# A change to a kernel

A Trainium2 kernel in raw Bass. Each change is traced through the code before it is run; then its result is given, and at the end why.

## The inputs

From the reference program:

~~~python
D_MODEL = 1024
BATCH = 1
SEQ = 1024
DEPTH = 2
N_MEM = 256
D_MAIN = D_MODEL
N_POOL_GROUPS = 4
POOL_WINDOWS = (2, 4, 8, 16)
POOL_GROUP = D_MAIN // N_POOL_GROUPS
FOX_HEADS = 16
FOX_HEAD_DIM = D_MAIN // FOX_HEADS
MEM_HEADS = 4
MEM_HEAD_DIM = 128
D_MEM = MEM_HEADS * MEM_HEAD_DIM
D_MIX = D_MAIN + D_MEM
D_IN = 2 * D_MIX
N_A = DEPTH // 2
N_B = DEPTH - N_A
Q_BLOCK = 128
ALPHA = (2 * DEPTH) ** 0.25
BETA = (8 * DEPTH) ** -0.25
LN_EPS = 1e-5
DEPTH_2 = 1
MIX_WIDTH = D_MODEL
GMLP_WIDTH = MIX_WIDTH // 2
RWKV_WIDTH = MIX_WIDTH - GMLP_WIDTH
HEAD_DIM = 64
GMLP_HEADS = GMLP_WIDTH // HEAD_DIM
RWKV_HEADS = RWKV_WIDTH // HEAD_DIM
CHUNK = 128
DECAY_LORA = 32
ICLR_LORA = 32
GATE_LORA = 96
RWKV_PROJ = 3 * RWKV_WIDTH + DECAY_LORA + ICLR_LORA + GATE_LORA
IN_WIDTH = 2 * GMLP_WIDTH + RWKV_PROJ
N_GROUPS = 4
EXPERTS_PER_GROUP = 8
N_EXPERTS = N_GROUPS * EXPERTS_PER_GROUP
TOP_K = 2
EXPERT_HIDDEN = 512
MOE_BLOCK = 128
RMS_EPS = 1e-6
GN_EPS = 64e-5
def setup_inputs(seed=0):
    out = dict(first_inputs(seed))
    for name, value in second_inputs(seed + 1).items():
        if name != "x":
            out[name + "_2"] = value
    return out
def setup_inputs(seed=0):
    import zlib
    import numpy as np
    out = dict(_drawn_inputs(seed))
    spreads = {}
    factors = {'mem': 2.888,
     'w_mem_kv': 2.747,
     'pool_scale': 3.359,
     'ada_b_2': 4.137,
     'norm1_g_2': 3.245,
     'gmlp_ln_w_2': 8.0,
     'gmlp_ln_b_2': 8.0,
     'gmlp_bs_2': 3.234,
     'rwkv_w2_2': 8.0,
     'rwkv_k_k_2': 21.809,
     'rwkv_k_a_2': 4.827,
     'rwkv_gn_w_2': 8.0,
     'rwkv_gn_b_2': 39.903,
     'norm2_g_2': 3.248,
     'router_group_b_2': 8.0,
     'router_expert_b_2': 25.15}
    for name, (base, spread) in spreads.items():
        noise = np.random.default_rng([zlib.crc32(name.encode()), seed]).standard_normal(out[name].shape)
        drawn = base * np.exp(spread * noise) if base else spread * noise
        out[name] = __import__('jax').numpy.asarray(drawn.astype(out[name].dtype))
    for name, factor in factors.items():
        out[name] = (out[name] * factor).astype(out[name].dtype)
    return out
~~~

## The kernel

This version passes the check below. Parts that the changes do not touch are left out, as marked.

~~~python
import math
from contextlib import ExitStack
import concourse.bass as bass
from concourse import mybir
F32 = mybir.dt.float32
F32R = mybir.dt.float32r
BF16 = mybir.dt.bfloat16
I32 = mybir.dt.int32
U32 = mybir.dt.uint32
ALU = mybir.AluOpType
ACT = mybir.ActivationFunctionType
X = mybir.AxisListType.X
P = 128
D = 1024
S = 1024
NT = S // P
ND = D // P
# ... lines 18 to 24 left out
N_MEM = 256
NM = N_MEM // P
# ... lines 27 to 37 left out
        self.banks, self.full, self.free = banks, full, free
        self.n, self.at = 0, {}
    def take(self, key):
        self.at[key] = self.n
        self.n += 1
        before = self.n - len(self.banks)
        return self.banks[self.at[key] % len(self.banks)], (before if before > 0 else None)
    def next(self):
        before = self.n + 1 - len(self.banks)
        return self.banks[self.n % len(self.banks)], (before if before > 0 else None)
    def nth(self, key):
        return self.at[key] + 1
# ... lines 50 to 53 left out
        self.sem, self.n = sem, 0
# ... lines 55 to 60 left out
        self.nc, self.ctx = nc, ctx
        self.of_stage = None
    def sem(self, name):
        if self.of_stage is None:
            return self.ctx.enter_context(self.nc.semaphore(name))
        self.of_stage.append(self.nc.alloc_semaphore(name=name))
        return self.of_stage[-1]
# ... lines 68 to 73 left out
    def sb(self, name, shape, dt=F32, ctx=None, **options):
        return (ctx or self.ctx).enter_context(self.nc.sbuf_tensor(name, shape, dt, **options))
# ... lines 76 to 79 left out
    bank, free = ring.next()
# ... lines 81 to 85 left out
        self.nc, self.E = nc, E
        self.hi_set = E.sem(name + "_x_hi_set")
# ... lines 88 to 91 left out
        E = self.E
# ... lines 93 to 95 left out
class SplitProducts:
    def __init__(self, nc, E, name, st, used):
        self.nc, self.E, self.used = nc, E, used
        self.slots = [E.sb(f"{name}_{i}", [P, ND, P], ctx=st) for i in range(2)]
        self.landed = [E.sem(f"{name}_landed{i}") for i in range(2)]
        self.hi, self.lo = ([E.sb(f"{name}_{x}{i}", [P, ND, P], F32R, ctx=st) for i in range(2)] for x in ("hi", "lo"))
        self.hi_set, self.split = E.sem(name + "_hi_set"), E.sem(name + "_split")
        self.ahead = len(E.w0_hi)
    def load(self, sp, n, src):
        if n >= self.ahead + 2:
            sp.wait_ge(self.split, n - self.ahead - 1)
        sp.dma_start(self.slots[n % 2][:], src).then_inc(self.landed[n % 2], 16)
    def split_weights(self, pool, end):
        for n in range(self.ahead, end):
# ... lines 110 to 112 left out
            pool.wait_ge(self.landed[b], 16 * ((n - self.ahead) // 2 + 1))
            self.nc.gpsimd.tensor_copy(self.hi[b][:], self.slots[b][:]).then_inc(self.hi_set, 1)
            pool.wait_ge(self.hi_set, n - self.ahead + 1)
            self.nc.gpsimd.tensor_tensor(self.lo[b][:], self.slots[b][:], self.hi[b][:].bitcast(F32), ALU.subtract).then_inc(self.split, 1)
    def project(self, pe, bank, n, hf):
        E, cols = self.E, slice(hf * HALF, (hf + 1) * HALF)
# ... lines 119 to 128 left out
def stage_constants(nc, E, A):
    with ExitStack() as st:
        mem_rows = E.sb("mem_rows", [P, NM, D], ctx=st)
# ... lines 132 to 138 stand in the diff
        small_landed = E.sem("small_landed")
        const_set = E.sem("const_set")
        groups = [("mem", m, h) for m in range(NM) for h in range(2)]
        groups += [("x", t, h) for t in range(NT) for h in range(2)]
# ... lines 143 to 149 stand in the diff
                sp.dma_start(E.pool_scale[:], A["pool_scale_cols"]).then_inc(small_landed, 16)
# ... lines 151 to 156 left out
            def _(pool):
                nc.gpsimd.memset(E.ident[:], 0.0).then_inc(id_set, 1)
                nc.gpsimd.memset(E.causal[:], 0.0).then_inc(id_set, 1)
                pool.wait_ge(id_set, 2)
                nc.gpsimd.affine_select(out=E.ident[:], in_=E.ident[:], compare_op=ALU.not_equal, fill=1.0, base=0,
                                        pattern=[[-1, P]], channel_multiplier=1).then_inc(id_set, 1)
                nc.gpsimd.affine_select(out=E.causal[:], in_=E.causal[:], compare_op=ALU.is_ge, fill=MASKED, base=0,
                                        pattern=[[-1, P]], channel_multiplier=1).then_inc(id_set, 1)
                for g, w in enumerate(POOL_WINDOWS):
                    nc.gpsimd.iota(E.icount[:, g, :], pattern=[[1, PAD]], base=1, channel_multiplier=0,
                                   allow_small_or_imprecise_dtypes=True).then_inc(const_set, 1)
            @block.tensor
# ... lines 169 to 176 stand in the diff
                        pe.wait_ge(x_landed2, 16)
# ... lines 178 to 180 left out
                    rows = mem_rows if what == "mem" else x_rows
# ... lines 182 to 209 left out
def stage_memory_kv(nc, E, A):
    with ExitStack() as st:
        halves, landed = E.kv_w, E.kv_landed
        ring = Ring(E.banks, E.sem("mkv_full"), E.sem("mkv_free"))
        split = SplitX(nc, E, "kv")
        with nc.Block() as block:
# ... lines 216 to 247 left out
            def _(pool):
                hi_set = E.sem("w0_first_hi_set")
# ... lines 250 to 259 left out
        self.nc, self.E, self.ringA, self.ringD = nc, E, ringA, ringD
# ... lines 261 to 270 left out
        nc, ring = self.nc, self.ringA
# ... lines 272 to 280 left out
        nc, ring = self.nc, self.ringA
# ... lines 282 to 291 left out
        nc, ring = self.nc, self.ringD
# ... lines 293 to 301 left out
        nc, ring = self.nc, self.ringA
# ... lines 303 to 319 left out
        nc, ring = self.nc, self.ringD
# ... lines 321 to 325 left out
        nc, ring = self.nc, self.ringA
# ... lines 327 to 336 left out
        nc, ring = self.nc, self.ringA
# ... lines 338 to 352 left out
        ringA = Ring(E.banks[0:4], E.sem("l0A_full"), E.sem("l0A_free"))
        ringD = Ring(E.banks[4:8], E.sem("l0D_full"), E.sem("l0D_free"))
# ... lines 355 to 359 left out
        order = []
# ... lines 361 to 488 left out
        self.nc, self.E, self.ring, self.rows_set, self.to, self.scale, self.shift = nc, E, ring, rows_set, to, scale, shift
        self.rows = [E.sb(f"{name}_rows{i}", [P, D], ctx=st) for i in range(2)]
# ... lines 491 to 509 left out
        nc, ring = self.nc, self.ring
# ... lines 511 to 518 left out
        nc, ring = self.nc, self.ring
# ... lines 520 to 526 left out
def stage_out(nc, E, A, layer, rows_in, rows_out, modulate=False, whole=NY):
    n = f"{layer}"
    with ExitStack() as st:
# ... lines 530 to 552 left out
        ringD = Ring(E.banks[0:4], E.sem("outD_full" + n), E.sem("outD_free" + n))
        ringA = Ring(E.banks[4:8], E.sem("outA_full" + n), E.sem("outA_free" + n))
        norm = NormTurn(nc, E, "n1", ringA, st, rows_set, E.xT, E.mod[:, ND:2 * ND], E.mod[:, 0:ND]) if modulate else None
        with nc.Block() as block:
            @block.tensor
            def _(pe):
# ... lines 559 to 569 left out
                for t in range(NT):
# ... lines 571 to 577 left out
                    for c, hf in by_chunk if t < NT - 1 else by_half:
# ... lines 579 to 591 left out
                        else:
                            hi, w_hi = y_hi[t % 2][:, c - whole, :], wo_hi[:, c - whole, cols]
# ... lines 594 to 702 left out
class Forget:
    def __init__(self, nc, E, A, ring, room, st):
        self.nc, self.E, self.A, self.ring = nc, E, A, ring
# ... lines 706 to 709 left out
        self.landed, self.stored = E.sem("wf_landed"), E.sem("cum_stored")
# ... lines 711 to 724 left out
        nc, E = self.nc, self.E
# ... lines 726 to 734 left out
    def softplus(self, act):
        nc, e, of = self.nc, self.e, self.set
# ... lines 737 to 742 left out
    def biased(self, dve, link):
        V, ring, of = self.nc.vector, self.ring, self.set
# ... lines 745 to 751 left out
    def sums(self, dve, link):
        V, of = self.nc.vector, self.set
# ... lines 754 to 757 left out
def stage_fox(nc, E, A):
# ... lines 759 to 761 left out
    with ExitStack() as st:
        land = E.sb("w1_land", [P, ND, P], ctx=st)
        w_hi, w_lo = E.w1_hi, E.w1_lo
# ... lines 765 to 775 left out
        ident, causal = (E.sb(f"fox_{x}", [P, P], BF16, ctx=st) for x in ("ident", "causal"))
# ... lines 777 to 794 left out
        of_slot = {}
# ... lines 796 to 818 left out
        def values_of(n):
# ... lines 820 to 826 stand in the diff
                def project(k, d0, d1):
# ... lines 828 to 905 left out
            def _(sp):
                def load_w(m):
                    wait(sp, w_split, m - FIRST)
                    sp.dma_start(land[:], columns(*loads[m])).then_inc(w_landed, 16)
                def load_ncum(hd):
                    if hd >= 2:
                        sp.wait_ge(score_free, 2 * (NT * (hd // 2) - 1) + hd % 2 + 1)
# ... lines 913 to 920 stand in the diff
                        for j in range(2):
                            load_ncum(2 * loads[m][1] + j)
                wo_rows = A["w_out"][1].rearrange("(c p) n -> p c n", p=P)
# ... lines 924 to 932 stand in the diff
                nc.gpsimd.tensor_copy(causal[:], E.causal[:]).then_inc(mask_set, 1)
                for m in range(FIRST, len(loads)):
# ... lines 935 to 937 left out
                    nc.gpsimd.tensor_copy(w_hi[b][:], land[:]).then_inc(w_hi_set, 1)
                    pool.wait_ge(w_hi_set, m - FIRST + 1)
                    nc.gpsimd.tensor_tensor(w_lo[b][:], land[:], w_hi[b][:].bitcast(F32), ALU.subtract).then_inc(w_split, 1)
# ... lines 941 to 1055 left out
def stage_memory_and_gates(nc, E, A, layer):
    n = f"{layer}"
    with ExitStack() as st:
        NW = 4
        with ExitStack() as raw:
            w = E.w1 + [E.sb(f"wm_{i}", [P, ND, P], ctx=raw) for i in range(2, NW)]
        w_lo = E.w1_lo + [E.sb(f"wm_lo{i}", [P, ND, P], F32R, ctx=st) for i in range(2, NW)]
        w_hi = E.w1_hi
        landed = E.w1_landed + [E.sem(f"wm_landed{i}") for i in range(2, NW)]
        w_hi_set, w_split = E.sem("wm_hi_set"), E.sem("wm_split")
        qT = [E.sb(f"mem_qT{i}", [P, S], ctx=st) for i in range(2)]
        ringA = Ring(E.banks[0:4], E.sem("mA_full"), E.sem("mA_free"))
        ringD = Ring(E.banks[4:8], E.sem("mD_full"), E.sem("mD_free"))
        attn = MemoryAttention(nc, E, layer, ringA, ringD, st)
        mod = Modulation(nc, E, A, ringD, st)
# ... lines 1071 to 1075 left out
        order = [("k", h) for h in range(MEM_HEADS)] + [("v", h) for h in range(MEM_HEADS)]
# ... lines 1077 to 1250 left out
HD = 64
NPAIR = RW // P
C = 64
# ... lines 1254 to 1266 left out
        self.nc, self.E, self.A, self.ring = nc, E, A, ring
        self.w = [E.sb(f"ada_{i}", [P, self.HD_, HALF], ctx=st) for i in range(2)]
        self.landed = [E.sem(f"ada_landed{i}") for i in range(2)]
# ... lines 1270 to 1273 left out
        self.rows = [E.sb(f"gate_rows{i}", [P, HALF], ctx=st) for i in range(2)]
# ... lines 1275 to 1278 left out
        A, gain = self.A, self.gain
        for to, src in ((self.c_cols[:], A["c_2_cols"]), (self.b[:], A["ada_b_2_cols"]),
                        (gain[:, 0:ND], A["norm1_g_2_cols"]), (gain[:, ND:2 * ND], A["norm2_g_2_cols"])):
# ... lines 1282 to 1302 left out
        V, to = self.nc.vector, self.sum[g % self.SUMS][:]
# ... lines 1304 to 1321 left out
        nc, E, part = self.nc, self.E, self.sum[g % self.SUMS]
        bank, free = self.ring.take(("ada", g))
# ... lines 1324 to 1331 left out
    def take(self, dve, link, g):
        V, E, ring = self.nc.vector, self.E, self.ring
        dve.wait_ge(ring.full, ring.nth(("ada", g)))
        bank = ring.bank(("ada", g))
        if g in self.GATES:
            i, hf = self.GATES.index(g) // 2, g % 2
            dve.wait_ge(self.b_landed[hf], 16 * (i + 1))
            link(dve, V.tensor_tensor(self.rows[hf][:], bank[:], self.rows[hf][:], ALU.add))
            dve.sem_inc(ring.free, 1)
            dve.sem_inc(self.rows_set, 1)
        else:
            V.tensor_tensor(E.mod[:, 4 * g:4 * g + 4], bank[:, 0:4], self.b[:, 4 * g:4 * g + 4], ALU.add).then_inc(ring.free, 1)
    def gains(self, dve, link):
        V, E, ring = self.nc.vector, self.E, self.ring
# ... lines 1346 to 1349 left out
def stage_rwkv_pairs(nc, E, A):
    with ExitStack() as st:
        NW = 3
# ... lines 1353 to 1373 left out
        full = E.sb("m_full", [P, P], ctx=st)
# ... lines 1375 to 1379 left out
        W = NT * C
        abT, akT, rbT, rkT, Xm, XT, T1 = (E.sb(x, [P, 2, W], ctx=st) for x in ("abT", "akT", "rbT", "rkT", "Xm", "XT", "LX"))
        L = E.sb("L", [P, LEVELS, 2, W], ctx=st)
        aAV, GH = (E.sb(x, [P, 2, NT, 2 * HD], ctx=st) for x in ("aAV", "GH"))
# ... lines 1384 to 1386 left out
        ringA = Ring(E.banks[0:4], E.sem("rwA_full"), E.sem("rwA_free"))
        ringD = Ring(E.banks[4:8], E.sem("rwD_full"), E.sem("rwD_free"))
# ... lines 1389 to 1394 stand in the diff
        win = w_in[:, :, 2 * GW:]
        KIND = "rkv"
        fill = {("small", 0): 1, ("first", 0): 3}
        for c in range(NPAIR):
            fill |= {("X", c): 1, ("ak", c): 1, ("GH", c): 1, ("N", c): 1}
# ... lines 1400 to 1423 left out
        chunks = [(t, slice(q * C, (q + 1) * C)) for t in range(NT) for q in range(2)]
        of = lambda t: slice(t * C, (t + 1) * C)
        other = lambda rows: slice(C - rows.start, P - rows.start)
        with nc.Block() as block:
            @block.tensor
            def _(pe):
                def take(ring, key):
                    bank, free = ring.take(key)
# ... lines 1432 to 1437 stand in the diff
                            bank = take(ringA, ("lora", i, hf))
# ... lines 1439 to 1534 left out
                def tail(c):
# ... lines 1536 to 1546 left out
                    pe.wait_ge(ringA.free, ringA.nth(("GH", c, 1, 1)))
                    heads = [slice(j * HD, (j + 1) * HD) for j in range(2)]
                    halves = [slice(q * C, (q + 1) * C) for q in range(2)]
                    of_tiles = [(q, rows, j, o) for q, rows in enumerate(halves) for j, o in enumerate(heads)]
# ... lines 1551 to 1557 left out
                    for t in range(NT):
                        for q, rows, j, o in of_tiles:
                            nc.tensor.matmul(banks[q][o, of(t)], tok["b"][rows, t, o], GH[rows, j, t, HD:2 * HD], start=True, stop=False)
                        for q, rows, j, o in of_tiles:
                            last = nc.tensor.matmul(banks[q][o, of(t)], tok["k"][rows, t, o], tok["v"][rows, t, o], start=False, stop=True)
# ... lines 1563 to 1574 stand in the diff
                            for j in range(2):
                                cols = slice((t % UNITS) * P + j * HD, (t % UNITS) * P + (j + 1) * HD)
                                for rows in halves:
                                    nc.tensor.matmul(bank[rows, cols], rbT[rows, j, of(t)], GH[rows, j, t, HD:2 * HD], start=True, stop=False)
# ... lines 1579 to 1584 stand in the diff
                for name, *args in script:
# ... lines 1586 to 1588 left out
            def _(sp):
# ... lines 1590 to 1618 left out
                        load(m)
# ... lines 1620 to 1625 stand in the diff
                def tail(c):
                    fill_("GH", c)
                    fill_("N", c)
                    sp.wait_ge(ringD.free, ringD.nth(("Q", c, 1)))
                    sp.wait_ge(ringA.free, ringA.nth(("Yi", c, 1)))
# ... lines 1631 to 1636 stand in the diff
                load_uv(0)
# ... lines 1638 to 1656 left out
                for name, *args in script:
                    if name in steps:
                        steps[name](*args)
                    if name == "fill" and args[0] == "level" and args[1] == NPAIR - 1:
# ... lines 1661 to 1666 stand in the diff
            @block.gpsimd
# ... lines 1668 to 1720 left out
            def _(act):
                def got(key):
# ... lines 1723 to 1728 stand in the diff
                            if i > 0 and hf == 0:
# ... lines 1730 to 1939 left out
                        V.tensor_tensor(chunk(QTs, q), u3(ringD.bank(("Q", c, q))), chunk(r[c % 2][:], q), ALU.add).then_inc(ringD.free, 1)
# ... lines 1941 to 1951 left out
EXPERTS = N_GROUPS * PER_GROUP
TOP_K = 2
EH = 512
ASSIGNED = S * TOP_K
OVER = (ASSIGNED - 1) // P
BLOCKS = EXPERTS + OVER
LOOPED = EXPERTS + 1
def stage_mix(nc, E, A, rows_in, rows_out, normed_out):
    H = GW // HD
    NR = N_GROUPS + EXPERTS
    with ExitStack() as st:
        sb = lambda name, shape, dt=F32: E.sb(name, shape, dt, ctx=st)
# ... lines 1964 to 1971 left out
        STREAMS = ("n", "mt", "uv", "qt", "yi", "v")
        stream = {x: [sb(f"s_{x}{i}", [P, 2 * GW if x == "uv" else 512]) for i in range(2)] for x in STREAMS}
        landed = {x: [E.sem(f"s_{x}_landed{i}") for i in range(2)] for x in STREAMS}
# ... lines 1975 to 1993 left out
        ringA = Ring(E.banks[0:2], E.sem("mixA_full"), E.sem("mixA_free"))
        ringO = Ring(E.banks[2:4], E.sem("mixO_full"), E.sem("mixO_free"))
        ringD = Ring(E.banks[4:8], E.sem("mixD_full"), E.sem("mixD_free"))
# ... lines 1997 to 2003 left out
        with nc.Block() as block:
            @block.tensor
            def _(pe):
                def take(ring, key):
                    bank, free = ring.take(key)
                    wait(pe, ring.free, free)
                    return bank
# ... lines 2011 to 2146 left out
                    sp.wait_ge(sems["rows"], t + 1)
# ... lines 2148 to 2179 left out
            def _(pool):
                pool.wait_ge(w_landed["ws"], 16)
                nc.gpsimd.affine_select(out=ws[:], in_=ws[:], compare_op=ALU.is_ge, fill=0.0, base=0,
                                        pattern=[[0, H], [-1, P]], channel_multiplier=1).then_inc(sems["tril"], 1)
            @block.scalar
            def _(act):
                def got(key):
                    act.wait_ge(ringA.full, ringA.nth(key))
                    return ringA.bank(key)
# ... lines 2189 to 2232 left out
            def _(dve):
# ... lines 2234 to 2238 left out
                def got(key):
                    dve.wait_ge(ringD.full, ringD.nth(key))
                    return ringD.bank(key)
# ... lines 2242 to 2329 left out
                        ins.then_inc(sems["rows"], 1)
# ... lines 2331 to 2344 left out
                for t in range(NT + 5):
# ... lines 2346 to 2367 left out
                    if 5 <= t:
                        V.tensor_tensor(E.logits[:, t - 5, :], got(("r", t - 5))[:, 0:NR], E.rb[:], ALU.add).then_inc(ringD.free, 1)
# ... lines 2370 to 2374 left out
UP_PIECES, DOWN_PIECES = ("g0", "g1", "u0", "u1"), ("d0", "d1")
PIECES = UP_PIECES + DOWN_PIECES
SPLIT_PIECES = ("g0", "g1", "u0", "u1", "d0", "d1")
def stage_experts(nc, E, A, normed, x_rows):
    NR = N_GROUPS + EXPERTS
    with ExitStack() as st:
        sb = lambda name, shape, dt=F32: E.sb(name, shape, dt, ctx=st)
# ... lines 2382 to 2390 left out
        ovexp = sb("ovexp", [P, OVER + 1])
        iota_j = sb("iota_j", [P, P])
        before = sb("before", [P, P])
        token_id = sb("token_id", [P, NT])
        slot, part_i, block_i = (sb(x, [P, NT], I32) for x in ("slot", "part_i", "block_i"))
# ... lines 2396 to 2408 stand in the diff
        x_hi, x_lo = [sb("e_x_hi0", [P, ND, P], F32R), odd[1]], [sb("e_x_lo0", [P, ND, P], F32R), odd[2]]
# ... lines 2410 to 2413 left out
        at_part = [tiles_of(w_hi["d0"][:, k * NT * P:(k + 1) * NT * P], P) for k in range(TOP_K)]
# ... lines 2415 to 2420 left out
        R = {x: E.sem("route_" + x) for x in ("consts", "gsub", "gexp", "ssub", "sexp", "both", "ranks", "places", "table", "idx", "over", "masks", "at_weight", "of_slot", "xm0", "xh0", "xl0", "xm1")}
        two = lambda name: [E.sem(f"{name}{i}") for i in range(2)]
        xg_in, y_out = (two(x) for x in ("xg_landed", "y_stored"))
        landed, hi_set, lo_set = ({x: E.sem(f"{n}_{x}") for x in SPLIT_PIECES} for n in ("landed", "hi_set", "lo_set"))
# ... lines 2425 to 2427 left out
        O = {x: E.sem("over_" + x) for x in steps + ("hi_set", "lo_set", "xg_landed", "y_stored", "through")}
        gate_b, up_b, xT_b, hT_b, down_b, rank_b = E.banks[0], E.banks[1], E.banks[2:4], E.banks[4], E.banks[5:7], E.banks[7]
# ... lines 2430 to 2433 left out
        def piece_of(x, e):
            n = (NHC if x[0] == "d" else ND) // 2
            half = int(x[1])
            return views[x[0]][bass.ds(e, 1), :, half * n:(half + 1) * n, :].rearrange("o p c n -> p (o c) n")
        def chunks(ap, x):
# ... lines 2439 to 2444 stand in the diff
        def blocks_in_turn(eng, step):
# ... lines 2446 to 2452 left out
        def blocks_filled(eng):
            eng.wait_ge(R["over"], 1)
            return eng.value_load(n_over[0:1, 0:1], min_val=0, max_val=OVER)
        def further_blocks(eng, filled, begin, step, end=None):
# ... lines 2457 to 2462 left out
        with nc.Block() as block:
            @block.sync
            def _(sp):
                first_over = []
                def expert(b):
                    if isinstance(b, int) and b == EXPERTS:
                        if not first_over:
                            sp.wait_ge(R["over"], 1)
                            first_over.append(sp.value_load(ovexp_i[0:1, 0:1], min_val=0, max_val=EXPERTS - 1))
# ... lines 2472 to 2479 stand in the diff
                sp.wait_ge(xg_in[0], 16)
                for x in UP_PIECES:
# ... lines 2482 to 2484 left out
                def step(b, s):
                    last = isinstance(b, int) and b + 2 >= LOOPED
                    if not last:
                        for x in UP_PIECES:
                            load(x, b + 2)
                    if not (isinstance(b, int) and b + 1 >= LOOPED):
                        for x in DOWN_PIECES:
                            load(x, b + 1)
                    if isinstance(b, int) and b + 1 == LOOPED:
                        for x in UP_PIECES:
                            sp.wait_ge(lo_set[x], LOOPED)
                        gain_ahead()
                def load_further(j):
                    e = sp.value_load(ovexp_i[0:1, bass.ds(j + 1, 1)], min_val=0, max_val=EXPERTS - 1)
                    for x in SPLIT_PIECES:
                        sp.dma_start(chunks(land[x][:], x), piece_of(x, e)).then_inc(landed[x], 16)
                blocks_in_turn(sp, step)
# ... lines 2502 to 2508 stand in the diff
# ... lines 2509 to 2516 left out
            def _(pe):
# ... lines 2518 to 2525 left out
                nc.tensor.matmul(rank_b[:, 0:NT * EXPERTS], before_r, flat, start=True, stop=True).then_inc(R["ranks"], 1)
# ... lines 2527 to 2603 left out
                def down_of(b):
                    pe.wait_ge(M["h_lo_set"], b + 1)
                    need(pe, M["y_set"], b)
                    down(M["down_full"], lambda x: pe.wait_ge(lo_set[x], b + 1), lambda x: kept_in(x, b))
                blocks_in_turn(pe, step)
                filled = blocks_filled(pe)
# ... lines 2610 to 2612 left out
                def further(j):
                    split = lambda x: pe.wait_ge(O["lo_set"], j * len(SPLIT_PIECES) + SPLIT_PIECES.index(x) + 1)
# ... lines 2615 to 2627 left out
                further_blocks(pe, filled, lambda: pe.wait_ge(M["y_set"], LOOPED), further)
            @block.gpsimd
            def _(pool):
                own = E.sem("route_pool")
                nc.gpsimd.iota(iota_j[:], pattern=[[1, P]], base=0, channel_multiplier=0,
                               allow_small_or_imprecise_dtypes=True).then_inc(R["consts"], 1)
                nc.gpsimd.memset(before[:], 0.0).then_inc(own, 1)
                pool.wait_ge(own, 1)
                nc.gpsimd.affine_select(out=before[:], in_=before[:], compare_op=ALU.is_gt, fill=-1.0, base=0,
# ... lines 2637 to 2649 stand in the diff
                    pool.wait_ge(M["y_set"], b + 1)
# ... lines 2651 to 2653 left out
                for b in range(LOOPED):
                    if b >= 2:
                        pool.wait_ge(M["xT_full"], 2 * (b - 1))
# ... lines 2657 to 2667 stand in the diff
                        if j >= 1:
                            pool.wait_ge(O["xT_full"], 2 * j)
                        gather(xg[0][:], LOOPED + j).then_inc(O["xg_landed"], 16)
                        pool.wait_ge(O["y_set"], j + 1)
                        add(LOOPED + j, yb[0]).then_inc(O["y_stored"], 16)
                        pool.wait_ge(O["y_stored"], 16 * (j + 1))
            @block.scalar
            def _(act):
# ... lines 2676 to 2683 left out
                def hi(x, b):
                    if kept_in(x, b) != x:
                        act.wait_ge(M["gate_full"], LOOPED)
                    elif x in free:
                        need(act, free[x], b)
                    elif isinstance(b, int) and b == 0:
# ... lines 2690 to 2697 stand in the diff
                for x in UP_PIECES:
# ... lines 2699 to 2733 left out
                blocks_in_turn(act, step)
# ... lines 2735 to 2741 stand in the diff
                    act.wait_ge(O["gate_full"], j + 1)
# ... lines 2743 to 2745 left out
                further_blocks(act, filled, lambda: act.wait_ge(M["down_full"], 2 * LOOPED), further)
            @block.vector
            def _(dve):
# ... lines 2749 to 2754 left out
                each = lambda ap, n: ap.rearrange("p (t o) -> p t o", o=1).broadcast_to([P, NT, n])
# ... lines 2756 to 2762 stand in the diff
                    link(dve, V.scalar_tensor_tensor(marks, marks, float(n), over_t(iota_j[:, 0:n], n), ALU.mult, ALU.add))
                    link(dve, V.tensor_reduce(first[:], marks, X, ALU.min))
                    link(dve, V.tensor_tensor(one, over_t(iota_j[:, 0:n], n), each(first[:], n), ALU.is_equal))
                link(dve, V.tensor_reduce(best[:], gl, X, ALU.max))
                V.tensor_tensor(gexp[:], gl, each(best[:], N_GROUPS), ALU.subtract).then_inc(R["gsub"], 1)
# ... lines 2768 to 2775 left out
                V.tensor_tensor(sexp[:], sel[:], each(best[:], PER_GROUP), ALU.subtract).then_inc(R["ssub"], 1)
# ... lines 2777 to 2804 left out
                for k, (one32, expert) in enumerate(((one32a, expert1), (one32b, expert2))):
# ... lines 2806 to 2813 left out
                    link(dve, V.tensor_tensor(at_block[k][:], over_t(iota_j[:, 0:TABLE], TABLE), each(block_f[k][:], TABLE), ALU.is_equal))
                    link(dve, V.tensor_tensor(at_block[k][:], at_block[k][:].bitcast(F32), each(token_id[:], TABLE), ALU.mult))
                    for h in range(2):
# ... lines 2817 to 2827 stand in the diff
                    link(dve, V.tensor_tensor(gprob[:], top0[:], den[:], ALU.mult))
# ... lines 2829 to 2841 left out
                def lo_x(m, b, s):
                    dve.wait_ge(m["x_hi_set"], b + 1)
                    V.tensor_tensor(x_lo[s][:], xm[s][:], x_hi[s][:].bitcast(F32), ALU.subtract).then_inc(m["x_lo_set"], 1)
                def lo_h(m, b):
                    dve.wait_ge(m["h_hi_set"], b + 1)
                    V.tensor_tensor(h_lo[:], hT_b.rearrange("p (c n) -> p c n", n=P), h_hi[:].bitcast(F32), ALU.subtract).then_inc(m["h_lo_set"], 1)
                def results(m, b, s):
# ... lines 2849 to 2854 left out
                    V.scalar_tensor_tensor(yb[s][:], down_rows, of_slot[:, of_block], gate[:], ALU.mult, ALU.mult).then_inc(m["y_set"], 1)
# ... lines 2856 to 2860 left out
                V.tensor_tensor(x_lo[0][:, 0:4, :], xm[0][:, 0:4, :], x_hi[0][:, 0:4, :].bitcast(F32), ALU.subtract).then_inc(R["xl0"], 1)
                dve.wait_ge(M["x_hi_set"], 1)
                V.tensor_tensor(x_lo[0][:, 4:8, :], xm[0][:, 4:8, :], x_hi[0][:, 4:8, :].bitcast(F32), ALU.subtract).then_inc(M["x_lo_set"], 1)
# ... lines 2864 to 2878 left out
                    V.tensor_copy(n_over[:], upto[:, EXPERTS - 1:EXPERTS]).then_inc(R["over"], 1)
# ... lines 2880 to 2912 left out
                filled = blocks_filled(dve)
# ... lines 2914 to 2917 left out
                        V.tensor_tensor(w_lo[x][:], land[x][:], w_hi[x][:].bitcast(F32), ALU.subtract).then_inc(O["lo_set"], 1)
# ... lines 2919 to 2932 left out
        sb = lambda name, shape, dt=F32: E.sb(name, shape, dt, ctx=st)
# ... lines 2934 to 2967 left out
def build_program(nc, A):
    with ExitStack() as ctx:
        E = Env(nc, ctx)
        E.psum = ctx.enter_context(nc.psum_tensor("psum", [P, 8 * HALF], F32))
        E.banks = [E.psum[:, i * HALF:(i + 1) * HALF] for i in range(8)]
        E.dve_chain = E.sem("dve_chain")
        E.chain_n = 0
        E.kv_landed = [E.sem(f"mkv_landed{i}") for i in range(2)]
        E.out_stored = E.sem("out_stored")
        E.w0_landed = [E.sem(f"w0_first_landed{i}") for i in range(2)]
        E.wo_first_landed = [E.sem(f"wo_first_landed{i}") for i in range(2)]
        E.wo1_landed = [E.sem(f"wo1_ahead_landed{i}") for i in range(6)]
        E.w_lora_landed = E.sem("w_lora_ahead_landed")
        E.cx_landed = [E.sem(f"cx_landed{t}") for t in range(NT)]
        E.gain_landed = E.sem("final_gain_landed")
        E.mix_ahead = {x: E.sem("mix_ahead_" + x) for x in ("o", "ws", "ln", "small")}
        E.w1_landed = [E.sem(f"w1_landed{i}") for i in range(2)]
        E.ncum_rows = nc.dram_tensor("ncum_rows", (FOX_HEADS, S), F32, kind="Internal").ap()
# ... lines 2986 to 2990 left out
        E.ident = E.sb("ident", [P, P])
        E.ones = E.sb("ones", [P, P])
        E.eps_ln = E.sb("eps_ln", [P, 1])
        E.eps_rms = E.sb("eps_rms", [P, 1])
# ... lines 2995 to 2997 left out
        E.mod_dram = nc.dram_tensor("mod_by_row", (2, D), F32, kind="Internal").ap()
# ... lines 2999 to 3100 left out
~~~

## The check

Each version is built for the chip and then run in the instruction-level simulator with its race detector on. The run must end, and the outputs must be finite and agree with the reference within bounds. A version can fail by a data race, a semaphore race, a deadlock, NaN or inf, wrong values, a read of memory that it has not written, or a refusal by the build. The simulator fills memory that was never written with NaN and refuses most reads of bytes that still belong to an earlier tile.

## Change 1, to the kernel above

~~~diff
--- before.py
+++ after.py
@@ -132,7 +132,7 @@
         x_rows = E.sb("x_rows", [P, NT, D], ctx=st)
         x_landed = E.sem("x_landed")
         x_landed2 = E.sem("x_landed2")
-        mem_landed = E.sem("mem_landed")
+        mem_landed = [E.sem(f"mem_landed{m}") for m in range(NM)]
         id_set = E.sem("id_set")
         turned = Ring(E.banks[0:4], E.sem("turn_full"), E.sem("turn_free"))
         turned2 = Ring(E.banks[4:8], E.sem("turn2_full"), E.sem("turn2_free"))
@@ -143,7 +143,8 @@
         with nc.Block() as block:
             @block.sync
             def _(sp):
-                sp.dma_start(mem_rows[:], A["mem"].rearrange("o (m p) d -> p (o m) d", p=P)).then_inc(mem_landed, 16)
+                for m in range(NM):
+                    sp.dma_start(mem_rows[:, m, :], A["mem"][0, m * P:(m + 1) * P, :]).then_inc(mem_landed[m], 16)
                 xv = A["x"].rearrange("o (t p) d -> p (o t) d", p=P)
                 sp.dma_start(x_rows[:, 0:4, :], xv[:, 0:4, :]).then_inc(x_landed, 16)
                 sp.dma_start(x_rows[:, 4:8, :], xv[:, 4:8, :]).then_inc(x_landed2, 16)
@@ -169,8 +170,8 @@
             def _(pe):
                 pe.wait_ge(id_set, 4)
                 for n, (what, t, h) in enumerate(groups):
-                    if what == "mem" and n == 0:
-                        pe.wait_ge(mem_landed, 16)
+                    if what == "mem" and h == 0:
+                        pe.wait_ge(mem_landed[t], 16)
                     if what == "x" and h == 0 and t == 0:
                         pe.wait_ge(x_landed, 16)
                     if what == "x" and h == 0 and t == 4:
@@ -820,7 +821,6 @@
             if n % 2 or n == 0:
                 return None
             return (n - 1) // NT, ((n - 1) % NT) // 2
-        mod_moved = E.sem("mod_rows_moved")
         with nc.Block() as block:
             @block.tensor
             def _(pe):
@@ -913,8 +913,6 @@
                     sp.dma_start(ncum[hd % 2][:], E.ncum_rows[hd:hd + 1, :].broadcast_to([P, S])).then_inc(ncum_landed[hd % 2], 16)
                 for j in range(2):
                     load_ncum(j)
-                sp.dma_start(E.mod_dram.rearrange("i (k p) -> p i k", p=P), E.mod[:, 3 * ND:5 * ND].rearrange("p (i k) -> p i k", i=2),
-                             allow_slow_non_contiguous=True).then_inc(mod_moved, 16)
                 for m in range(FIRST, len(loads)):
                     load_w(m)
                     if loads[m] == ("v", loads[m][1]) and loads[m][1] > 0:
@@ -924,9 +922,6 @@
                 sp.wait_ge(ringP.full, ringP.nth(tuple(pieces[-1][:3])))
                 for i in range(6):
                     sp.dma_start(E.wo1[:, 2 * i:2 * i + 2, :], wo_rows[:, 2 * i:2 * i + 2, :]).then_inc(E.wo1_landed[i], 16)
-                sp.wait_ge(mod_moved, 16)
-                sp.dma_start(E.mod_rows[:].rearrange("p (i k) -> p i k", i=2), E.mod_dram.rearrange("i (p k) -> p i k", p=P)).then_inc(mod_moved, 16)
-                sp.wait_ge(mod_moved, 32)
             @block.gpsimd
             def _(pool):
                 nc.gpsimd.tensor_copy(ident[:], E.ident[:]).then_inc(mask_set, 1)
@@ -1389,6 +1384,7 @@
         w_uv = E.sb("w_uv", [P, ND, UVW], ctx=st)
         uv_rows = [E.sb(f"uv_rows{i}", [P, UVW], ctx=st) for i in range(2)]
         router_landed = E.sem("router_landed")
+        modT, modT_set, mod_moved = E.sb("modT", [2 * ND, P], ctx=st), E.sem("modT_set"), E.sem("mod_rows_moved")
         uv_landed, uv_stored = E.sem("w_uv_landed"), [E.sem(f"uv_stored{i}") for i in range(2)]
         S_ = {x: E.sem("rw_" + x) for x in ("shift", "sq", "cc", "front", "level", "exp1", "exp2", "exp3", "lora", "stored", "tanh", "rstore", "ab")}
         w_in = A["w_in_2"][0].rearrange("(c p) n -> p c n", p=P)
@@ -1432,6 +1428,8 @@
                     wait(pe, ring.free, free)
                     return bank
                 def lora():
+                    bank = take(ringA, ("mod",))
+                    nc.tensor.transpose(bank[0:2 * ND, 0:P], E.mod[:, 3 * ND:5 * ND], E.ident[:]).then_inc(ringA.full, 1)
                     pe.wait_ge(E.w_lora_landed, 16)
                     for i, (lo, n) in enumerate(LORAS):
                         for hf in range(NH):
@@ -1563,12 +1561,6 @@
                             if t == NT - 1 and j == 1:
                                 last.then_inc(ringD.full, 1)
                     fill_("N", c)
-                    banks = [take(ringD, ("Q", c, q)) for q in range(2)]
-                    for t in range(NT):
-                        for q, rows, j, o in of_tiles:
-                            last = nc.tensor.matmul(banks[q][o, of(t)], GH[rows, j, t, 0:HD], rbT[rows, j, of(t)], start=True, stop=True)
-                            if t == NT - 1 and j == 1:
-                                last.then_inc(ringD.full, 1)
                     for th in range(2):
                         bank = take(ringA, ("Yi", c, th))
                         for t in range(UNITS * th, UNITS * (th + 1)):
@@ -1579,6 +1571,12 @@
                                 for rows in halves:
                                     last = nc.tensor.matmul(bank[rows, cols], rkT[rows, j, of(t)], tok["v"][rows, t, heads[j]], start=False, stop=True)
                         last.then_inc(ringA.full, 1)
+                    banks = [take(ringD, ("Q", c, q)) for q in range(2)]
+                    for t in range(NT):
+                        for q, rows, j, o in of_tiles:
+                            last = nc.tensor.matmul(banks[q][o, of(t)], GH[rows, j, t, 0:HD], rbT[rows, j, of(t)], start=True, stop=True)
+                            if t == NT - 1 and j == 1:
+                                last.then_inc(ringD.full, 1)
                     fill_("Yi", c)
                 steps = {"lora": lora, "proj": proj, "small": small_, "sums": sums, "turn": turn, "A": a_part, "AV": av, "level": level, "tail": tail,
                          "fill": fill_}
@@ -1620,6 +1618,9 @@
                 def turn(c):
                     sp.wait_ge(ringA.free, ringA.nth(("tv", c, 1)))
                     sp.dma_start(E.v_dram[:, :, c * P:(c + 1) * P], tok["v"][:]).then_inc(S_["rstore"], 16)
+                    if c == 0:
+                        sp.wait_ge(ringA.free, ringA.nth(("mod",)))
+                        sp.dma_start(E.mod_dram.rearrange("i (k p) -> (i k) p", p=P), modT[:]).then_inc(mod_moved, 16)
                 def a_part(c):
                     for name in ("ab", "X", "ak", "rb", "rk"):
                         fill_(name, c)
@@ -1631,6 +1632,9 @@
                     for to, src in ((E.mt_dram, MTs), (E.n_dram, Ns), (E.qt_dram, QTs)):
                         sp.dma_start(to[:, c * S:(c + 1) * S], src).then_inc(S_["stored"], 16)
                     sp.dma_start(E.yi_dram[:, :, c * P:(c + 1) * P], Yi).then_inc(S_["stored"], 16)
+                    if c == 0:
+                        sp.wait_ge(mod_moved, 16)
+                        sp.dma_start(E.mod_rows[:].rearrange("p (i k) -> p i k", i=2), E.mod_dram.rearrange("i (p k) -> p i k", p=P)).then_inc(mod_moved, 16)
                     fill_("Yi", c)
                 for m in range(NW):
                     load(m)
@@ -1661,6 +1665,7 @@
                         ahead(args[2])
                 sp.wait_ge(S_["stored"], 64 * NPAIR)
                 sp.wait_ge(router_landed, 64)
+                sp.wait_ge(mod_moved, 32)
                 for i in range(2):
                     sp.wait_ge(uv_stored[i], 16 * (len(units) // 2))
                 sp.wait_ge(S_["rstore"], 16 * NPAIR)
@@ -1723,6 +1728,7 @@
                     act.wait_ge(ringA.full, ringA.nth(key))
                     return ringA.bank(key)
                 def lora():
+                    nc.scalar.copy(modT[:], got(("mod",))[0:2 * ND, 0:P]).then_inc(ringA.free, 1)
                     for i, (_, n) in enumerate(LORAS):
                         for hf in range(NH):
                             bank = got(("lora", i, hf))
@@ -2396,13 +2402,13 @@
         part, block_f = sb("part", [P, NT]), [sb(f"block_f{k}", [P, NT]) for k in range(TOP_K)]
         weight = [sb(f"weight{k}", [P, NT]) for k in range(TOP_K)]
         weight_hi, weight_lo = ([sb(f"weight_{x}{k}", [P, NT], F32R) for k in range(TOP_K)] for x in ("hi", "lo"))
-        unfilled, of_slot = sb("unfilled", [P, BLOCKS]), sb("of_slot", [P, BLOCKS])
+        of_slot = sb("of_slot", [P, BLOCKS])
         TABLE = BLOCKS + BLOCKS % 2
         at_block = [sb(f"at_block{k}", [P, NT, TABLE], F32R) for k in range(TOP_K)]
         PIECE = ND * EH // 2
         odd = [sb("xg1", [P, D]), sb("e_x_hi1", [P, ND, P], F32R), sb("e_x_lo1", [P, ND, P], F32R)]
         land = {x: sb("land_" + x, [P, PIECE]) for x in SPLIT_PIECES}
-        idx, row = (sb(x, [P, BLOCKS], I32) for x in ("idx", "row"))
+        row = sb("row", [P, BLOCKS], I32)
         ovexp_i, n_over = sb("ovexp_i", [P, OVER + 1], I32), sb("n_over", [P, 1], I32)
         w_hi, w_lo = ({x: sb(f"{h}_{x}", [P, PIECE], F32R) for x in SPLIT_PIECES} for h in ("hi", "lo"))
         xg, xm = [sb("xg0", [P, D]), odd[0]], [sb("e_xm", [P, ND, P])] * 2
@@ -2439,6 +2445,10 @@
             return ap.rearrange("p (c n) -> p c n", n=D if x[0] == "d" else EH)
         def kept_in(x, b):
             return "g" + x[1] if x[0] == "d" and isinstance(b, int) and b == LOOPED - 1 else x
+        last_landed = {x: E.sem(f"last_landed_{x}") for x in DOWN_PIECES}
+        blocks_of = lambda x: LOOPED - (x in DOWN_PIECES)
+        def landed_of(x, b):
+            return (landed[x], b * 16 + 16) if kept_in(x, b) == x else (last_landed[x], 16)
         def need(eng, sem, value):
             if not isinstance(value, int) or value > 0:
                 eng.wait_ge(sem, value)
@@ -2472,8 +2482,11 @@
                         return first_over[0]
                     return b
                 def load(x, b):
-                    need(sp, lo_set[x], b)
-                    sp.dma_start(chunks(land[x][:], x), piece_of(x, expert(b))).then_inc(landed[x], 16)
+                    if kept_in(x, b) != x:
+                        sp.wait_ge(lo_set[kept_in(x, b)], LOOPED)
+                    else:
+                        need(sp, lo_set[x], b)
+                    sp.dma_start(chunks(land[kept_in(x, b)][:], x), piece_of(x, expert(b))).then_inc(landed_of(x, b)[0], 16)
                 for x in SPLIT_PIECES:
                     load(x, 0)
                 sp.dma_start(gate[:], E.gates[:, D:2 * D]).then_inc(gate_landed, 16)
@@ -2502,7 +2515,7 @@
                 filled = blocks_filled(sp)
                 def begin():
                     for x in SPLIT_PIECES:
-                        sp.wait_ge(landed[x], 16 * LOOPED)
+                        sp.wait_ge(landed[x], 16 * blocks_of(x))
                         sp.wait_ge(lo_set[x], LOOPED)
                     sp.wait_ge(E.gain_landed, 16)
                 def further(j):
@@ -2637,13 +2650,17 @@
                                         pattern=[[1, P]], channel_multiplier=-1).then_inc(R["consts"], 1)
                 nc.gpsimd.iota(e128[:], pattern=[[P, EXPERTS]], base=0, channel_multiplier=0,
                                allow_small_or_imprecise_dtypes=True).then_inc(own, 1)
-                nc.gpsimd.iota(token_id[:], pattern=[[P, NT]], base=1, channel_multiplier=1,
+                nc.gpsimd.iota(token_id[:], pattern=[[P, NT]], base=-2 * S, channel_multiplier=1,
                                allow_small_or_imprecise_dtypes=True).then_inc(own, 1)
                 nc.gpsimd.memset(keep, 1.0).then_inc(own, 1)
                 pool.wait_ge(own, 4)
                 nc.gpsimd.memset(keep.rearrange("p (e t) -> p e t", t=NT)[:, :, 0:1], 0.0).then_inc(R["consts"], 1)
+                nc.gpsimd.memset(xg[0][:], 0.0).then_inc(own, 1)
+                nc.gpsimd.memset(xg[1][:], 0.0).then_inc(own, 1)
+                pool.wait_ge(own, 6)
                 pool.wait_ge(R["idx"], 1)
-                gather = lambda to, b: nc.gpsimd.indirect_dma_start(to, None, normed[:, :], bass.IndirectOffsetOnAxis(ap=idx[:, b:b + 1], axis=0))
+                gather = lambda to, b: nc.gpsimd.indirect_dma_start(to, None, normed[:, :], bass.IndirectOffsetOnAxis(ap=row[:, b:b + 1], axis=0),
+                                                                   bounds_check=S - 1, oob_is_err=False)
                 add = lambda b, y: nc.gpsimd.indirect_dma_start(x_rows[:, :], bass.IndirectOffsetOnAxis(ap=row[:, b:b + 1], axis=0), y[:], None,
                                                                 bounds_check=S - 1, oob_is_err=False, compute_op=ALU.add)
                 def add_block(b):
@@ -2657,11 +2674,11 @@
                     gather(xg[b % 2][:], b).then_inc(xg_in[b % 2], 16)
                     if b >= 4:
                         add_block(b - 4)
+                pool.wait_ge(R["over"], 1)
+                filled = pool.value_load(n_over[0:1, 0:1], min_val=0, max_val=OVER)
                 for b in range(LOOPED - 4, LOOPED):
                     add_block(b)
                 pool.wait_ge(y_out[0], 16 * (EXPERTS // 2 + 1))
-                pool.wait_ge(R["over"], 1)
-                filled = pool.value_load(n_over[0:1, 0:1], min_val=0, max_val=OVER)
                 with pool.If(filled > 1):
                     pool.wait_ge(M["xT_full"], 2 * LOOPED)
                     for j in range(OVER - 1):
@@ -2690,8 +2707,8 @@
                         act.wait_ge(R["of_slot"], 1)
                     else:
                         need(act, M["down_full"], b * 2)
-                    act.wait_ge(landed[x], b * 16 + 16)
-                    nc.scalar.copy(w_hi[kept_in(x, b)][:], land[x][:]).then_inc(hi_set[x], 1)
+                    act.wait_ge(*landed_of(x, b))
+                    nc.scalar.copy(w_hi[kept_in(x, b)][:], land[kept_in(x, b)][:]).then_inc(hi_set[x], 1)
                 def hi_x(b, s):
                     act.wait_ge(M["xm_set"], b + 1)
                     nc.scalar.copy(x_hi[s][:], xm[s][:]).then_inc(M["x_hi_set"], 1)
@@ -2735,7 +2752,7 @@
                 filled = blocks_filled(act)
                 def further(j):
                     for n, x in enumerate(SPLIT_PIECES):
-                        act.wait_ge(landed[x], j * 16 + 16 * (LOOPED + 1))
+                        act.wait_ge(landed[x], j * 16 + 16 * (blocks_of(x) + 1))
                         nc.scalar.copy(w_hi[x][:], land[x][:]).then_inc(O["hi_set"], 1)
                     act.wait_ge(O["xm_set"], j + 1)
                     nc.scalar.copy(x_hi[0][:], xm[0][:]).then_inc(O["x_hi_set"], 1)
@@ -2756,7 +2773,7 @@
                 over_t = lambda ap, n: ap.rearrange("p (o n) -> p o n", o=1).broadcast_to([P, NT, n])
                 def lo(x, b):
                     dve.wait_ge(hi_set[x], b + 1)
-                    V.tensor_tensor(w_lo[kept_in(x, b)][:], land[x][:], w_hi[kept_in(x, b)][:].bitcast(F32), ALU.subtract).then_inc(lo_set[x], 1)
+                    V.tensor_tensor(w_lo[kept_in(x, b)][:], land[kept_in(x, b)][:], w_hi[kept_in(x, b)][:].bitcast(F32), ALU.subtract).then_inc(lo_set[x], 1)
                 def first_max(values, marks, one, n, top, first):
                     link(dve, V.tensor_reduce(top[:], values, X, ALU.max))
                     link(dve, V.tensor_tensor(marks, values, each(top[:], n), ALU.is_lt))
@@ -2817,11 +2834,9 @@
                         four = slice(h * NT // 2, (h + 1) * NT // 2)
                         V.tensor_tensor(at_part[k][:, four, :], over_t(iota_j[:], P)[:, four, :], each(part[:], P)[:, four, :], ALU.is_equal).then_inc(R["places"], 1)
                 dve.wait_ge(R["table"], 1)
-                V.tensor_scalar(idx[:], rank_b[:, 0:BLOCKS], -1.0, 0.0, ALU.add, ALU.max).then_inc(R["idx"], 1)
+                V.tensor_scalar(row[:], rank_b[:, 0:BLOCKS], float(2 * S), None, ALU.add).then_inc(R["idx"], 1)
                 lo("g0", 0)
                 lo("g1", 0)
-                link(dve, V.tensor_scalar(unfilled[:], rank_b[:, 0:BLOCKS], 0.0, float(4 * S), ALU.is_equal, ALU.mult))
-                link(dve, V.scalar_tensor_tensor(row[:], rank_b[:, 0:BLOCKS], -1.0, unfilled[:], ALU.add, ALU.add))
                 def weights():
                     link(dve, V.tensor_reduce(den[:], gexp[:], X, ALU.add))
                     link(dve, V.reciprocal(den[:], den[:]))
~~~

### Trace

1. The hunks, in order.
- Constants: `mem_landed` becomes two semaphores, with one DMA for each half of `mem_rows`. PE waits `mem_landed[t]` at `h == 0`.
- Fox: `mod_moved`, its two DMAs and its waits go.
- RWKV: `modT` [16,128], `modT_set` and `mod_moved` are added. A PE transpose goes through a new ringA key `("mod",)`, followed by an ACT copy and two SP DMAs. The Q matmuls (ringD) move behind Yi (ringA).
- Experts, routing: `unfilled` and `idx` go, and `row` serves both gather and add. The token base becomes -2048, gathers get a bounds check, and `xg[0]` and `xg[1]` are zeroed.
- Experts, weights: the last block's down pieces land in `land["g0"]` and `land["g1"]` on `last_landed`, and the counts follow `blocks_of`.
- Experts, Pool: `value_load` moves earlier.

2. Memory rows. Groups run (mem,0,0), (mem,0,1), (mem,1,0), (mem,1,1). PE waits `mem_landed[0]` ≥ 16 at n=0 and `mem_landed[1]` ≥ 16 at n=2. Each semaphore has one DMA, so 16 means that half has fully landed. The source `A["mem"][0, m*128:(m+1)*128, :]` is [128,1024], equal to the destination. Closed.

3. Who fills `E.mod[:, 24:40]` before the transpose? The removed fox DMA read these columns near the start of its SP stream with no wait printed for them, so they came from an earlier block. RWKV is placed later in the file. `Modulation.take` writes `E.mod` in a class whose printed use is in `stage_memory_and_gates`. No writer in RWKV is printed.

4. Transpose legality. The input is fp32 [128,16], the identity is `E.ident` fp32 [128,128], and the output `bank[0:16, 0:128]` is 512 bytes, inside one bank. ACT may read PSUM and write SBUF. `modT[i*8+k, p] = E.mod[p, 24+i*8+k]`. The DRAM view `(i k) p` places it at i*1024 + k*128 + p, the address that the removed view `p i k` gave. Same contents.

5. Ring accounting for `("mod",)`. PE takes it first in `lora`, and ACT evacuates it first in its own `lora`, adding one full and one free. Later keys use `nth(key)`, which moves with the count. If `lora` opens ringA, the slot is 0, SP waits `ringA.free` ≥ 1, and `tv` (waited just before) is already later. A key taken before `lora` would also precede it on ACT under the same script; those script lines are left out. The shift in bank assignment follows `take`.

6. `mod_moved`. In turn 0 the DMA adds 16. In tail 0 SP waits 16, then issues the read of `mod_dram`, reaching 32, with a wait for 32 at the end. The Trainium skill's DMA page requires a completion wait between a DMA write and a dependent DMA read, and that wait is present. Only one DMA is in flight on the semaphore at a time. Is `mod_rows` read before RWKV ends? No such reader is printed. `modT_set` is never used, which is harmless.

7. Q after Yi. Q reads `GH` and `rbT`; Yi reads `GH`, `rbT`, `rkT` and `tok["v"]`. Could ACT, once through Yi of pair c, overwrite `GH` while Q(c) reads it? A new `GH` needs `ringA.full` from GH products of pair c+1, issued by PE after Q(c). The TensorE page states that matmuls complete in program order, so Q(c) is finished. The same argument covers `rbT` where it is evacuated from an `rb` product; that evacuation line is left out. ringD still has N then Q, and ringA still has Yi. Before the store SP waits `ringD.free` at Q(c,1) and `ringA.free` at Yi(c,1), so both sources are complete. Could Q starve? Its banks are freed by DVE's earlier ringD work, which needs nothing from Q. No cycle appears.

8. Token arithmetic. `token_id` = 128t + p - 2048, from -2048 to -1025. A filled slot's sum is token - 2048, so `row` is the token. An unfilled slot sums to 0, so `row` is 2048, past `bounds_check=1023`, and is skipped by gather and add. Does F32R lose digits? Magnitudes up to 2048 need at most 11 significant bits, against 10 before; the Trainium skill does not give F32R's width. The kernel's hi/lo split of weights implies a format holding about half of fp32's 24 bits, which covers 11. Conversion to int32 is exact.

9. `row` ordering. DVE writes it once and increments `R["idx"]`; Pool waits 1 before any gather, and adds follow. The former later write of `row` is gone, along with `unfilled` reads of `rank_b`, so PE's later use of that bank has fewer readers to race.

10. Skipped gather rows. `own` reaches 1, then 4 after two iotas and the memset of `keep`, then 6 after the two `xg` memsets. Pool waits 6, so `xg` is zero before gathers 0 and 1. At b=2 a skipped row keeps block 0's finite row. Its result goes only to an out-of-range `row`, so no output takes it. The memset covers all 1024 columns. Does `xg[1]`, named `odd[0]`, also hold routing scratch before `R["idx"]`? The definitions of `keep` and `one32a` are left out, so this cannot be shown; no printed line maps them there.

11. Last down pieces. LOOPED is 33. SP step 0 loads d for block 1 after `lo_set["d0"]` ≥ 1. Step 15 loads d block 16 after 16. Step 30 loads g block 32. Step 31 loads no up pieces (31+2 ≥ 33), then loads d block 32 into `land["g0"]` after `lo_set["g0"]` ≥ 33. That is DVE's last subtraction from `land["g0"]`, which follows ACT's copy through `hi_set`. It depends on the g load of step 30 and not on d 32, so no cycle. Size: 2 chunks of 1024 = 2048 = PIECE.

12. Readers of block 32. ACT waits `last_landed[x]` ≥ 16 and copies `land["g0"]`; DVE reads the same buffer after `hi_set["d0"]` ≥ 33. `landed["d0"]` ends at 32·16 = 512, and `begin` waits 16·32 plus `lo_set["d0"]` ≥ 33, which covers the final readers of `land["g0"]`. Further block 0 raises `landed["d0"]` to 528, ACT's wait of 16·33. For g the final is 528 and the further wait 544. Does `gain_ahead` fill `land["g0"]`? Its body is left out, but `load_further` overwrites all six `land` buffers, so the gain cannot survive there.

13. Early `value_load`. Pool waits `R["over"]` after all 33 gathers. SP needed the same signal before loading block 32, so DVE sets it without waiting for the last adds. No cycle.

14. Space. RWKV grows by 512 bytes a partition, while experts shrink by two small tiles. No total can be formed.

15. Forecast. No fault is shown by the printed lines. The riskiest new access is the DMA of d block 32 into `land["g0"]`, closed by `sp.wait_ge(lo_set[kept_in(x, b)], LOOPED)`. What remains open is the early memset of `xg[1]`, should hidden views share it. The change is expected to pass.

Verdict before the run: it passes the check (chance of passing: 69 in 100).

### Result

The version failed with a data race.

~~~text
RaceCondition: Single-core race (core 0)
WRITE(final_gain) without proper synchronization with prior op WRITE(land_g0) that updates last_landed_d0 to 16, but this WRITE only waited on last_landed_d0 >= 0. Both are SDMA packets (numbered per (queue, engine) ring, over the whole run, in the order their producers registered them): prior is packets on HWDGE queue of SP (qSPDynamicHW) engines 0,1,2,3,4,5,6,7,8,9,10,11,12,13,14,15 (#568 on engine 0); current is packets on HWDGE queue of SP (qSPDynamicHW) engines 0,1,2,3,4,5,6,7,8,9,10,11,12,13,14,15 (#570 on engine 0): same ring (engine 0), but no packet from #568 up to (not including) #57 [cut]
Prior Instruction I-21991 :  SP DMACopy wait:S[lo_set_g0]>=33 out=[dt.float32@land_g0_set:[[2048, 128], [1, 2048]], R64[SP_bcreg0_lo:SP_bcreg0_hi]] in=[dt.float32@in_moe_w_down_2_set:R[SP_tmp_21973][[4096, 128], [1, 2048]], R64[SP_bcreg0_lo:SP_bcreg0_hi]] queue=qSPDynamicHW mode=Copy oob_is_err=True cce_op=AluOpType.bypass single_packet=False ant_dge_precooked=True  update:S[last_landed_d0]+=16
Current Instruction I-21998 :  SP DMACopy wait:S[lo_set_u1]>=33 out=[dt.float32@final_gain_set:[[1024, 128], [1, 1024]]] in=[dt.float32@in_final_norm_g_2_set:[[0, 128], [1, 1024]]] queue=qSPDynamicHW mode=Copy oob_is_err=True cce_op=AluOpType.bypass single_packet=False ant_dge_precooked=True  update:S[final_gain_landed]+=16
~~~

## Trying a fix

The message names the SP DMA of `final_gain`, whose last wait is `lo_set_u1` ≥ 33, as the current write, and the SP DMA of down piece `d0` into `land_g0`, which raises `last_landed_d0` to 16, as the prior one. So `final_gain` covers bytes of `land["g0"]`. SP issues the down load of block 32 at step 31. At step 32 it waits `lo_set[x]` ≥ 33 for `UP_PIECES` only, then calls `gain_ahead()`. Before the change those waits named the last readers of `land["g0"]`; now `kept_in` in `load` adds a later write and later readers. One ring does not order two writes. The repair must wait for DVE's subtraction of `d0` block 32, which follows ACT's copy and the landing. `d1` in `land["g1"]` needs the same, so `SPLIT_PIECES` covers both.

~~~diff
--- before.py
+++ after.py
@@ -2505,5 +2505,5 @@
                             load(x, b + 1)
                     if isinstance(b, int) and b + 1 == LOOPED:
-                        for x in UP_PIECES:
+                        for x in SPLIT_PIECES:
                             sp.wait_ge(lo_set[x], LOOPED)
                         gain_ahead()
~~~

`lo_set["d0"]` reaches 33 only after `last_landed`, ACT's copy and DVE's subtraction, so the gain follows every use of `land["g0"]` by the looped blocks. `lo_set` ends at 33 for each down piece, and both loads were issued at step 31, so the new wait needs nothing later from SP and no cycle appears. Space is unchanged. What remains is a fault hidden behind this late one, in the further blocks or in the values. Chance of passing: 85 in 100.

The patched version passed the check.

The run confirms that waiting for DVE's subtractions of the down pieces before `gain_ahead()` closes the race; the patched version was not run on a chip. It cures the fault and keeps the change. "`d1` in `land["g1"]` needs the same" is not shown: the message names only `land_g0`, and no run tested the `d1` wait alone. Given up is the gain load's overlap with those subtractions. No second place to mend is printed. The body of `gain_ahead` and the placement of `final_gain` are left out, so the overlap with `land["g0"]` rests on the message.

## Why change 1 failed

The landing of a load and the reads of it by ACT and DVE must be ordered before the next write to the same bytes. One wait on the last of them is enough, and the order of the DMA queue does not supply it. Before the change, down pieces of the last block landed in `land["d0"]` and `land["d1"]`, so `lo_set["g0"]` ≥ 33 did mark the last use of `land["g0"]` by the looped blocks.

A chip would be exposed too. The Trainium skill's DMA page says that two DMAs through the same engine and queue are not ordered in their writes, and the gain could also land before ACT or DVE reads the down weights. Not run on a chip.

The trace in hindsight. Step 12 went wrong. It asked "Does `gain_ahead` fill `land["g0"]`?" and closed with "`load_further` overwrites all six `land` buffers, so the gain cannot survive there". Survival of the gain was not the question; further blocks are conditional, and a handling of the gain around them was not excluded.

The printed code hinted at the dependence: SP waits for the `UP_PIECES` immediately before `gain_ahead()`, and `begin` waits `E.gain_landed` before further loads. These guards are purposeful if the gain lies on up-piece landing space. Step 11 placed the new load correctly but never carried it to the step 32 wait. It was also false in calling the subtraction behind `lo_set["g0"]` ≥ 33 "DVE's last subtraction from `land["g0"]`": it is the last one for the gate piece, and DVE subtracts from that buffer once more for d block 32, as step 12 itself says. Step 15 was therefore wrong to call the new access closed by the wait before the load, since that wait orders only the earlier users of the buffer.

Step 8 inferred F32R's width from the hi/lo split; that is an inference, not a printed fact. The possible sharing left open in step 10 also stands in the patched version, which passed the check.

To carry over. When a change gives a landing buffer one more load after its old last use, recheck every wait that used the old final count as proof that the buffer was free, including the wait before a DMA for a later stage.
